# A change to a kernel

A Trainium2 kernel in raw Bass. Each change is traced through the code before it is run; then its result is given, and at the end why.

## The inputs

From the reference program:

~~~python
D_MODEL = 1024
BATCH = 1
SEQ = 256
DEPTH = 2
MEM_LEN = 256
HEAD_DIM = 64
SELF_WIDTH = 3 * D_MODEL // 4
N_MOBA_HEADS = SELF_WIDTH // HEAD_DIM
N_DIFF_HEADS = SELF_WIDTH // (2 * HEAD_DIM)
N_MEM_HEADS = 4
MEM_WIDTH = N_MEM_HEADS * HEAD_DIM
A_IN = 3 * SELF_WIDTH + MEM_WIDTH
B_IN = SELF_WIDTH + MEM_WIDTH
D_FF = 4 * D_MODEL
MOBA_BLOCK = 256
MOBA_TOPK = 3
Q_BLOCK = 128
MOBA_Q_CHUNK = 32
ROPE_THETA = 10000.0
EPS = 1e-6
NEG = -1e30
N_A_LAYERS = DEPTH // 2
N_B_LAYERS = DEPTH - N_A_LAYERS
DEPTH_2 = 1
CHUNK = 64
MIX_WIDTH = D_MODEL
A_WIDTH = MIX_WIDTH // 2
B_WIDTH = MIX_WIDTH - A_WIDTH
A_HEADS = A_WIDTH // HEAD_DIM
B_HEADS = B_WIDTH // HEAD_DIM
KV_LATENT = 128
IDX_HEADS = 4
IDX_DIM = 32
TOPK_MAX = 256
NUM_BUCKETS = 32
MAX_DISTANCE = 128
ROPE_BASE = 10000.0
RMS_EPS = 1e-6
GN_EPS = 1e-5
FFN_HIDDEN = ((-(-(8 * D_MODEL) // 3) + 255) // 256) * 256
IN_WIDTH = sum(IN_SIZES)
IN_OFFSETS = [int(o) for o in np.cumsum(IN_SIZES)[:-1]]
def setup_inputs(seed=0):
    out = dict(first_inputs(seed))
    for name, value in second_inputs(seed + 1).items():
        if name != "x":
            out[name + "_2"] = value
    return out
def setup_inputs(seed=0):
    import zlib
    import numpy as np
    out = dict(_drawn_inputs(seed))
    spreads = {}
    factors = {'a_lambda': 3.282,
     'a_mem_norm': 8.0,
     'kv_norm': 4.868,
     'b_norm_attn': 8.0,
     'b_mem_norm': 8.0,
     'q_norm_w_2': 8.0,
     'k_norm_w_2': 8.0,
     'kv_norm_w_2': 6.984,
     'rel_bias_2': 5.981,
     'ret_gn_w_2': 7.887,
     'ret_gn_b_2': 6.938,
     'norm2_w_2': 4.229}
    for name, (base, spread) in spreads.items():
        noise = np.random.default_rng([zlib.crc32(name.encode()), seed]).standard_normal(out[name].shape)
        drawn = base * np.exp(spread * noise) if base else spread * noise
        out[name] = __import__('jax').numpy.asarray(drawn.astype(out[name].dtype))
    for name, factor in factors.items():
        out[name] = (out[name] * factor).astype(out[name].dtype)
    return out
~~~

## The kernel

This version passes the check below. Parts that the changes do not touch are left out, as marked.

~~~python
from contextlib import ExitStack
import math
import numpy as np
import concourse.bass as bass
from concourse import mybir
F32 = mybir.dt.float32
F32R = mybir.dt.float32r
BF16 = mybir.dt.bfloat16
ACT = mybir.ActivationFunctionType
ALU = mybir.AluOpType
AX_X = mybir.AxisListType.X
P = 128
TOK = 256
NT = TOK // P
D = 1024
KT = D // P
DH = 64
COLS = 512
UK = 4
RING = 4
FRING = 3
AHEAD = 3
SELF = 768
DFF = 4096
CHUNKS = DFF // COLS
FFN = 2816
FCHUNK = 256
# ... lines 28 to 30 left out
NEG = -1e30
# ... lines 32 to 36 left out
Q_QB, Q_KA, Q_IK, Q_C = 16, 20, 21, 22
MAX8 = 8
LAM_INIT = 0.8 - 0.6 * math.exp(-0.3 * 0)
SCALE = DH ** -0.5
IDX_SCALE = 32 ** -0.5
IDX_W_SCALE = 4 ** -0.5
SMALL = 292
# ... lines 44 to 67 left out
    return out
class Step:
# ... lines 70 to 76 stand in the diff
        if len(cols) == 1:
# ... lines 78 to 80 left out
        else:
            at, parts = 0, []
# ... lines 83 to 91 left out
    STEPS = []
    count = Step()
# ... lines 94 to 100 stand in the diff
        st = Step()
        kinds[kind] = kinds.get(kind, -1) + 1
        st.kind, st.name = kind, f"{kind} {kinds[kind]}"
        STEPS.append(st)
        return st
    def program(engine):
        steps = list(STEPS)
        at = {st.name: st for st in STEPS}
# ... lines 109 to 113 left out
    with ctx:
        def sb(name, shape, dt=F32):
            return ctx.enter_context(nc.sbuf_tensor(name, shape, dt))
        def sem(name):
            return ctx.enter_context(nc.semaphore(name))
        raw = sb("raw", [P, RING, UK * COLS])
        whi = sb("whi", [P, RING, UK * COLS], F32R)
        wlo = sb("wlo", [P, RING, UK * COLS], F32R)
        x = sb("x", [P, NT, D])
        sets = [sb(f"set{i}", [P, KT, 2, TOK], F32R) for i in range(2)]
        set_hi, set_lo = ([s[:, :, part, :] for s in sets] for part in range(2))
        o_nat = sb("o_nat", [P, NT, D])
        zq = sb("zq", [P, 2, NT, COLS])
        rt = sb("rope_tmp", [P, 2, COLS])
        qk = sb("qk", [P, 24, TOK])
# ... lines 129 to 131 left out
        memkv = sb("memkv", [P, 2, COLS])
        rope1 = sb("rope1_sb", [P, NT, 4 * 32])
# ... lines 134 to 140 stand in the diff
        subln = sb("subln", [P, P])
        kvn = sb("kvn", [P, P])
# ... lines 143 to 145 left out
        selmask = sb("selmask", [P, NT, TOK], BF16)
# ... lines 147 to 157 left out
        score = [o_nat[:, 0, SMALL + 4:SMALL + 4 + P], e[:, 1, COLS - TOK:COLS]]
        work = wT[:, 1, COLS - TOK:COLS]
        btoep = [memkv[:, :, :].rearrange("p a b -> p (a b)").rearrange("p (h n) -> p h n", h=4),
# ... lines 161 to 165 left out
        lamrow = rt[:, 0, 0:256].rearrange("p (a b d) -> p a b d", a=2, b=2)
        lamprod = rt[:, 0, 256:384].rearrange("p (a d) -> p a d", a=2)
# ... lines 168 to 174 stand in the diff
            assert ncol[0] <= STATS, ncol
            return stat[:, ncol[0] - n:ncol[0]]
        pb = lambda n: ctx.enter_context(nc.psum_tensor(n, [P, 2, COLS], F32))
        Pp, Tp, Sp, Op = pb("proj"), pb("turn"), pb("score"), pb("outp")
        Pb, Tb, Sb, Ob = ([pair[:, i, :] for i in range(2)] for pair in (Pp, Tp, Sp, Op))
# ... lines 180 to 184 left out
        lo_done = sem("lo_done")
        mul_done = sem("mul_done")
# ... lines 187 to 192 left out
        s_full = sem("s_full")
        nmax_done = sem("nmax_done")
        exp_done = sem("exp_done")
# ... lines 196 to 198 left out
        o_evac = sem("o_evac")
        resid_done = sem("resid_done")
# ... lines 201 to 207 stand in the diff
        up_lo = sem("up_lo")
# ... lines 209 to 212 left out
        sel_done = sem("sel_done")
# ... lines 214 to 216 left out
        qn_done = sem("qn_done")
        qsq_done = sem("qsq_done")
        decayed = sem("decayed")
# ... lines 220 to 228 left out
        heads_zeroed = sem("heads_zeroed")
        consts_made = sem("consts_made")
# ... lines 231 to 235 left out
        bias_vec, bias_stored = sem("bias_vec"), sem("bias_stored")
# ... lines 237 to 246 left out
        def turn_operand(src, half, gains, ready, set_free, cols=None):
# ... lines 248 to 260 left out
        def multiply(u, lhs, k0, use, bank, start, stop, hold=False, tiles=range(NT)):
# ... lines 262 to 271 left out
        def half_around(action, us, h, lhs, use, bank="P"):
            done = multiply_around(action, us[h], lhs, UK * h, use, bank, h == 0, h == 1)
            split(us[h] + AHEAD)
            return done
        def evacuate(u, pieces, scale, slot_free=None, silu=False, bank="P"):
# ... lines 277 to 283 left out
        def rope_chunk(u, slot, table, scale, slot_free, bank="P"):
# ... lines 285 to 298 left out
        def turn_heads(src, blocks, pieces, ready):
            use = [t_use(), t_use()]
            for t in range(NT):
                st = add("turn_heads")
                st.t, st.src, st.blocks, st.pieces, st.ready, st.use = t, src, blocks, pieces, ready, use
            return use
# ... lines 305 to 320 stand in the diff
            count.o += 1
            f = free["O", n % 2]
            free["O", n % 2] = (o_evac, n + 1)
            return n, f
        ITEMS = []
        def scores(kind, pair, t, q, k, need):
# ... lines 327 to 332 left out
            if kind == "diff":
                both = (col(2), col(2)) if t == 0 else ITEMS[-1].both
# ... lines 335 to 344 stand in the diff
            it.w = count.w
# ... lines 346 to 360 left out
        def inverse_use(st, summed=True):
# ... lines 362 to 375 left out
        def statistics(src, ready, factor=None, kind="plain"):
# ... lines 377 to 398 left out
        def out_units(w, rows=(0, 512)):
            return [unit(w, r, [(c, COLS)]) for r in rows for c in (0, COLS)]
        def mul_chunk_half(us, h, lhs, uses, bank="P", mixed=()):
# ... lines 402 to 414 left out
        x1 = [half_around(lambda: turn_x(0, "a_norm_attn", 0), memA, 1, 1, m1[1])]
        def mem_pieces(slot):
# ... lines 417 to 423 stand in the diff
            return lambda t: (rope_done, 2 * r + t + 1)
        ev = evacuate(memA[1], mem_pieces(0), rs_mem)
# ... lines 426 to 433 left out
        mkA = turn_heads(zq[:, 0], [0, 1], mem_keys, chunk_ready(ev.chunk))[-1]
        zfree[0] = mkA + 1
# ... lines 436 to 442 stand in the diff
        def mem_item(p, t, qneed, kneed):
            return scores("mem", p, t, 6 + p, mk[:, p, :], max(qneed, kneed))
        def diff_item(h, t):
            return scores("diff", h, t, h, qk[:, 16 + h, :], h_use[h // 2])
        h_use = [turn_heads(zq[:, 1], [0, 1, 2, 3], qk_pieces(0), rope_ready(r0.rope))[-1]]
# ... lines 448 to 454 stand in the diff
        split(v0[0] + AHEAD)
# ... lines 456 to 459 left out
        ev = evacuate(v0[1], [((0, 512), lambda t: v[:, t, 0:512])], rs_x)
# ... lines 461 to 481 left out
            multiply(memB[h], 1, UK * h, mB[h], "P", h == 0, h == 1, hold=True, tiles=[t])
# ... lines 483 to 502 left out
        ev = evacuate(memB[1], mem_pieces(1), rs_mem, slot_free=zfree[1])
# ... lines 504 to 547 left out
        def mlp(w_up, w_down, hset, use0, r1, gain):
# ... lines 549 to 557 left out
            stt = statistics(x, (resid_done, r1.r + 2), kind="square")
# ... lines 559 to 567 stand in the diff
            count.up += 2 * CHUNKS
# ... lines 569 to 571 left out
        def mlp_end(base, gain, scale):
            ul = base + 4 * CHUNKS - 2
            mlp_step = STEPS[-1]
            uset, xset = mlp_step.uset, mlp_step.hset
# ... lines 576 to 582 left out
        sc, base = mlp(A["a_w_up"][0], A["a_w_down"][0], 1, uses_a, r, g_at("a_norm_mlp"))
        a0, r1, last = mlp_end(base, g_at("b_norm_attn"), sc)
# ... lines 585 to 596 left out
        evacuate(q1[1], [((0, 512), lambda t: zq[:, 1, t, :])], rs_b, slot_free=zfree[1])
        r1_ = rope(1, 256, rope1)
# ... lines 599 to 605 stand in the diff
        mul_chunk_half(k0, 1, 0, xk, mixed=(m[0], m[1]))
# ... lines 607 to 613 stand in the diff
        attend(m[0], memV); attend(m[1], memV); turn_weights(m[2]); turn_weights(m[3])
# ... lines 615 to 621 left out
        ev = evacuate(kv1[1], [((0, 256), lambda t: zq[:, 0, t, 0:256]), ((256, 512), lambda t: v[:, t, 0:256])],
                      rs_b, slot_free=zfree[0])
# ... lines 624 to 633 left out
        ev = evacuate(v1[1], [((0, 512), lambda t: v[:, t, 256:768])], rs_b)
# ... lines 635 to 644 left out
        (uses_a, r), _ = finish_attention(A["b_w_out"][0], c[8:12], o8, q0[1], 1, g_at("b_norm_mlp"), v_all,
                                          lambda: None)
        st = add("late_loads")
        st.o = count.o
        sc, base = mlp(A["b_w_up"][0], A["b_w_down"][0], 0, uses_a, r, g_at("b_norm_mlp"))
        a0, r1, last = mlp_end(base, g_at("norm1_w_2"), sc)
        w = A["w_in_2"][0]
        at = 512 + SMALL
# ... lines 653 to 665 left out
        ev = evacuate(sm[1], [((0, SMALL), lambda t: zs[:, t, :])], rs_2)
        small = add("small_norm")
        inverse_use(small)
        small.chunk, small.ss, small.rs = ev.chunk, col(2), col(2)
        mul_chunk_half(kb, 1, 0, xb, "S")
        rk = rope_chunk(kb[1], 1, rope2, rs_2, zfree[1], "S")
        mul_chunk_half(qb, 0, 0, xb, "O")
        INDEX_BLOCK = [8, 10, 9, 11]
# ... lines 674 to 680 stand in the diff
        def index_scores(t):
            n = P * (t + 1)
            per = COLS // n
# ... lines 684 to 686 left out
            for b in range(4 // per):
                count.dots += 1
                st.banks.append(s_use((dots_done, count.dots)))
# ... lines 690 to 699 stand in the diff
            st.o, st.o_free = o_use()
# ... lines 701 to 710 left out
            multiply(us[h], 0, UK * h, use[h], "P", h == 0, h == 1, hold=True, tiles=[t])
# ... lines 712 to 715 left out
        kava.use, kava.s, kava.ss, kava.rs = sn_use, s_use((kava_done, 1)), col(2), col(2)
        va_need = (kava_done, 1)
        step("index_sum", i0)
        step("shared_key_sum", kava)
# ... lines 720 to 726 stand in the diff
        select(i0, 0, 4)
        step("shared_key_norm", kava)
        qb_use = turn_heads(zq[:, 0], [0, 1, 2, 3], pairs(0, Q_QB, 4), rope_ready(rq.rope))[-1]
# ... lines 730 to 732 left out
        ev = evacuate(vb[1], [((0, 512), lambda t: v[:, t, 0:512])], rs_2)
# ... lines 734 to 750 left out
        ev = evacuate(qa[1], [((0, 512), lambda t: zq[:, 0, t, :])], rs_2, slot_free=zfree[0])
        qn = add("query_norm")
        inverse_use(qn)
        qn.chunk, qn.ss, qn.rs = ev.chunk, col(16), col(16)
        split(qa[1] + AHEAD)
        last = retention_out(3)
        group = add("group_center")
        inverse_use(group)
        group.o, group.mu, group.va, group.rs = last[1], col(16), col(16), col(16)
        step("query_scale", qn)
        tile(gb, 0, 0, xb)
        step("group_sum", group)
# ... lines 763 to 769 stand in the diff
        tile(gb, 1, 1, xb)
# ... lines 771 to 785 left out
        multiply(ua, 1, UK, o2, "P", True, False, hold=True, tiles=[0])
# ... lines 787 to 789 left out
        multiply(ua, 1, UK, o2, "P", True, False, hold=True, tiles=[1])
# ... lines 791 to 793 left out
        multiply(ub, 1, UK, o2, "S", True, False, hold=True, tiles=[0])
# ... lines 795 to 798 left out
        multiply(ub, 1, UK, o2, "S", True, False, hold=True, tiles=[1])
# ... lines 800 to 826 left out
        st = add("ffn")
        st.base, st.uset, st.hset, st.t0, st.hi0 = fbase, 1, 0, count.t, count.hi
        st.relu0, st.rs = count.relu2, rs_f
        st.freed = {b: [free[b, t] for t in range(NT)] for b in "PSO"}
        st = add("store")
        st.u, st.rs, st.r = len(UNITS) - 1, rs_f, count.resid
        N_UNITS = len(UNITS)
        slot, prev, fills = [], [], []
# ... lines 835 to 843 left out
        def shaped(buf, u):
            un = UNITS[u]
            return buf[:, slot[u], 0:un.nk * un.n].rearrange("p (k n) -> p k n", k=un.nk)
# ... lines 847 to 941 left out
        def _(pool):
            chain = [0]
            def behind(ins):
                chain[0] += 1
                ins.then_inc(pool_chain, 1)
                pool.wait_ge(pool_chain, chain[0])
# ... lines 948 to 956 left out
            def inverse_of_sums(st, dst, ss, n, eps=EPS):
                pool.wait_ge(sum_done, st.sum)
                inverse_rms(dst, ss, n, eps).then_inc(inverse_done, 1)
            for st in program("POOL"):
                if st.kind == "setup":
                    behind(pool.memset(ident[:], 0.0))
                    pool.affine_select(out=ident[:], in_=ident[:], compare_op=ALU.not_equal, fill=1.0, base=0,
                                       pattern=[[-1, P]], channel_multiplier=1).then_inc(consts_made, 1)
# ... lines 965 to 967 left out
                    pool.memset(identb[:], 0.0)
# ... lines 969 to 981 stand in the diff
                elif st.kind == "lambda":
                    pool.wait_ge(lam_done, 1)
                elif st.kind == "statistics":
                    pool.wait_ge(ss_done, st.sums + 1)
# ... lines 986 to 990 left out
                    if st.what == "final":
                        pool.wait_ge(ss_done, st.sums + 2)
                        behind(inverse_rms(st.r2, st.ss2, D))
                        pool.tensor_tensor(st.rs, st.rs, st.r2, ALU.mult).then_inc(rstd_done, 1)
# ... lines 995 to 1003 stand in the diff
                    inverse_of_sums(st, st.rs, st.ss, P)
# ... lines 1005 to 1008 left out
                elif st.kind == "group_gate":
# ... lines 1010 to 1014 left out
                    pool.wait_ge(*st.st.gate)
# ... lines 1016 to 1033 stand in the diff
                one = (lambda u: split_hi(u)) if isinstance(j, int) else (lambda u: split_hi_loop(u, j, peel, 4))
                one(u0)
                if peel:
                    act.wait_ge(mul_done, j * 8 + (2 * st.base + 4))
# ... lines 1038 to 1067 left out
            def silu(st, multiplied, bank=Pb):
                for t in range(NT):
                    act.wait_ge(mul_done, multiplied + (t + 1))
                    act.activation(zq[:, 1, t, 0:FCHUNK], bank[t][:, 0:FCHUNK], ACT.Silu, scale=st.rs.rs[:, t:t + 1])\
                       .then_inc(silu_done, 1)
            def biases(h):
                return bass.AP(bias_dram.tensor, h * 512, [[1, P], [512, 4], [1, TOK]])
# ... lines 1075 to 1081 stand in the diff
                    split_hi(st.u)
                elif st.kind == "square_sum":
                    st = st.st
                    act.wait_ge(*st.ready)
                    if st.src is mem_nat:
                        act.wait_ge(mem_landed[0], 16)
                    act.activation(junk[:, 0, :], st.src[:, 0, :], ACT.Square, accum_out=st.ss[:, 0:1]).then_inc(ss_done, 1)
                elif st.kind == "statistics":
                    act.activation(junk[:, 1, :], st.src[:, 1, :], ACT.Square, accum_out=st.ss[:, 1:2]).then_inc(ss_done, 1)
                elif st.kind == "normed_statistics":
                    act.wait_ge(x_normed, 1)
                    act.wait_ge(ss_done, st.st.sums + 1)
# ... lines 1094 to 1113 left out
                elif st.kind == "evacuate":
                    t = st.t
                    if t == 0:
                        act.wait_ge(rstd_done, st.scale.n_done)
                    act.wait_ge(mul_done, 2 * st.u + t + 1)
                    if st.slot_free and t == 0:
                        act.wait_ge(t_full, st.slot_free)
                    for i, ((a, b), dst) in enumerate(st.pieces):
                        ins = act.activation(dst(t), banks[st.bank][t][:, a:b], ACT.Silu if st.silu else ACT.Copy,
                                             scale=st.scale.rs[:, t:t + 1])
                    ins.then_inc(chunk_evac, 1)
                elif st.kind == "turn_heads":
# ... lines 1126 to 1133 stand in the diff
                    act.wait_ge(t_full, it.use + 1)
                    if it.before:
                        act.wait_ge(o_full, it.before.o + 1)
                    m = it.n * (1 if it.kind == "diff" else 2)
# ... lines 1138 to 1156 stand in the diff
                    if it.kind == "diff":
# ... lines 1158 to 1160 left out
                        act.activation(junk1[:], Ob[it.o % 2][:, 0:P], ACT.Square, accum_out=it.oss).then_inc(osq_done, 1)
                elif st.kind == "late_loads":
                    act.wait_ge(o_evac, st.o)
                    act.dma_start(fgb, A["final_norm"].partition_broadcast(P)).then_inc(late_landed, 16)
                elif st.kind == "bias_load":
                    act.wait_ge(mul_done, 2 * st.u + 2)
                    for i in range(2):
                        act.dma_start(btoep[i], biases(4 * i)).then_inc(bias_landed, 16)
# ... lines 1169 to 1211 left out
        def _(pe):
            def wait(pair):
                if pair is not None:
                    pe.wait_ge(*pair)
            def wait_turned(n):
                wait(turned(n - 1))
                wait(turned(n))
# ... lines 1219 to 1222 left out
            def half_unit(u, t, lhs, k0, out_, start, stop):
                n = UNITS[u].n
                wh, wl = shaped(whi, u), shaped(wlo, u)
                for k in range(UK):
                    ins = products(out_[:, 0:n], set_hi[lhs][:, k0 + k, tok(t)], set_lo[lhs][:, k0 + k, tok(t)],
                                   wh[:, k, :], wl[:, k, :], start and k == 0, stop and k == UK - 1)
                ins.then_inc(mul_done, 1)
# ... lines 1230 to 1244 left out
            def up_pair(u, h, q, hset, pair):
                wh, wl = shaped(whi, u), shaped(wlo, u)
                for i in range(2):
                    cols = slice((2 * q + i) * P, (2 * q + i + 1) * P)
                    for k in range(UK):
                        moving = sets[hset][:, UK * h + k, :, :].rearrange("p s n -> p (s n)")
                        pe.matmul(pair[:, i, :], wh[:, k, cols], moving, start=h == 0 and k == 0, stop=False)
                for i in range(2):
                    cols = slice((2 * q + i) * P, (2 * q + i + 1) * P)
                    for k in range(UK):
# ... lines 1255 to 1319 stand in the diff
            def ffn_down(st, u, k0, first, last, between=None):
                wh, wl = shaped(whi, u), shaped(wlo, u)
                for c, b in enumerate("SO"):
                    for t in range(NT):
                        if first:
                            wait(st.freed[b][t])
# ... lines 1326 to 1357 left out
            for st in program("PE"):
# ... lines 1359 to 1374 left out
                elif st.kind == "multiply":
# ... lines 1376 to 1379 left out
                    pe.wait_ge(lo_done, st.u + 1)
                    for t in st.tiles:
                        if st.start:
                            wait(st.freed[t])
                        half_unit(st.u, t, st.lhs, st.k0, banks[st.bank][t], st.start, st.stop)
                elif st.kind == "turn_heads":
                    t = st.t
                    n = st.use[t]
                    pe.wait_ge(*st.ready(t))
                    wait(turned(n - 2))
                    for i, b in enumerate(st.blocks):
# ... lines 1391 to 1416 stand in the diff
                        pe.wait_ge(w_done, it.w)
                    else:
                        pe.wait_ge(exp_done, it.exp + 1)
                    wait(turned(it.use - 2))
# ... lines 1421 to 1425 left out
                elif st.kind == "attend":
# ... lines 1427 to 1431 left out
                    O = Ob[it.o % 2]
# ... lines 1433 to 1461 left out
                elif st.kind == "index_scores":
                    wait_turned(st.use)
                    for b, (s, freed) in enumerate(st.banks):
# ... lines 1465 to 1469 left out
                        ins.then_inc(s_full, 1)
                elif st.kind == "shared_kv":
                    wait_turned(st.use)
                    s, freed = st.s
                    wait(freed)
                    for t in range(NT):
                        ins = pe.matmul(Sb[s % 2][:, tok(t)], qk[:, Q_C, tok(t)],
                                        wukv[:, :, :].rearrange("p a b -> p (a b)"), start=True, stop=True)
# ... lines 1478 to 1490 stand in the diff
                    wait(st.o_free)
# ... lines 1492 to 1510 left out
        def _(dve):
            chain = [0]
            def behind(ins):
                chain[0] += 1
                ins.then_inc(dve_chain, 1)
                dve.wait_ge(dve_chain, chain[0])
# ... lines 1517 to 1608 left out
            for st in program("DVE"):
# ... lines 1610 to 1657 left out
                elif st.kind == "statistics":
                    if st.what == "final":
# ... lines 1660 to 1662 left out
                        for t in range(NT):
# ... lines 1664 to 1676 stand in the diff
                    ins = dve.reciprocal(it.rs, it.rs)
# ... lines 1678 to 1685 left out
                elif st.kind == "attend":
                    it = st.it
                    O = Ob[it.o % 2][:, 0:P]
# ... lines 1689 to 1776 left out
                elif st.kind == "select":
# ... lines 1778 to 1783 left out
                    if r == TOPK // MAX8 - 1:
# ... lines 1785 to 1798 stand in the diff
                            if n > P:
                                ins = dve.tensor_scalar(dst[:, P:n], src[:, P:n], dec[:, a, 8 + h:9 + h], None,
                                                        ALU.mult)
                        ins.then_inc(decayed, 1)
# ... lines 1803 to 1851 left out
                        dve.scalar_tensor_tensor(out=xs, in0=bank_of["SO"[c]][t][:], scalar=st.rs.rs[:, t:t + 1],
                                                 in1=xs, op0=ALU.mult, op1=ALU.add).then_inc(resid_done, 1)
# ... lines 1854 to 1865 left out
~~~

## The check

Each version is built for the chip and then run in the instruction-level simulator with its race detector on. The run must end, and the outputs must be finite and agree with the reference within bounds. A version can fail by a data race, a semaphore race, a deadlock, NaN or inf, wrong values, a read of memory that it has not written, or a refusal by the build. The simulator fills memory that was never written with NaN and refuses most reads of bytes that still belong to an earlier tile.

## Change 1, to the kernel above

~~~diff
--- before.py
+++ after.py
@@ -70,7 +70,6 @@
     pass
 def build(nc, A, out):
     UNITS = []
-    BOTH = set()
     def unit(w, rows, cols, nk=UK):
         n = sum(c for _, c in cols)
         view = lambda r, k, c0, c: w[r:r + P * k, c0:c0 + c].rearrange("(k p) n -> p k n", p=P)
@@ -94,7 +93,7 @@
     count.t, count.hi, count.chunk, count.s, count.o, count.resid = 0, 0, 0, 0, 0, 0
     count.rstd, count.rope, count.exp, count.relu2, count.osq, count.ss = 0, 0, 0, 0, 0, 0
     count.decayed, count.w, count.dots, count.rope_read = 0, 0, 0, 0
-    count.up, count.inverse, count.sums, count.tile_steps = 0, 0, 0, 0
+    count.up, count.inverse, count.sums = 0, 0, 0
     free = {}
     kinds = {}
     def add(kind):
@@ -134,7 +133,7 @@
         rope2 = sb("rope2_sb", [P, NT, 4 * 32])
         ident = sb("ident", [P, P])
         identb = sb("identb", [P, P], BF16)
-        cmask = sb("cmask", [P, P], BF16)
+        cmask = sb("cmask", [P, 3, P], BF16)
         flip = sb("flip", [P, P])
         tri = sb("tri", [P, P])
         gcol = sb("gcol", [P, len(GAINS) * KT])
@@ -168,7 +167,6 @@
         onehot = e[0:32, 0, :]
         biasvec = e[0:8, 1, :]
         grow = [qk[0:len(group) * KT, 23 - i, 0:P] for i, group in enumerate((GAINS[:FIRST], GAINS[FIRST:]))]
-        headq = qk[:, 0:16, :].rearrange("p (b c) n -> p b c n", c=2)
         ncol = [0]
         def col(n):
             ncol[0] += n
@@ -201,7 +199,6 @@
         ss_done = sem("ss_done")
         rstd_done = sem("rstd_done")
         up_copied = sem("up_copied")
-        tile_steps = sem("tile_steps")
         up_added = sem("up_added")
         up_squared = sem("up_squared")
         up_hi = sem("up_hi")
@@ -305,16 +302,19 @@
         LOW, HIGH, ALL = slice(0, DH), slice(DH, P), slice(0, P)
         HALF = [LOW, HIGH]
         tok = lambda t: slice(t * P, (t + 1) * P)
-        def pairs(a, first, n):
-            return [(ALL, slice(a, a + n), lambda t: qk[:, first:first + n, tok(t)])]
-        def heads(a, first, n):
-            return [(LOW, slice(a, a + n), lambda t: headq[LOW, first:first + n, 0, tok(t)]),
-                    (HIGH, slice(a, a + n), lambda t: headq[HIGH, first:first + n, 1, tok(t)])]
+        def pairs(a, first, n, scale=1.0):
+            return [(ALL, slice(a, a + n), lambda t: qk[:, first:first + n, tok(t)], scale)]
         def s_use(release):
             n = count.s
             count.s += 1
             f = free["S", n % 2]
             free["S", n % 2] = release
+            return n, f
+        def both_s(release):
+            n = count.s
+            count.s += 2
+            f = [free["S", b] for b in range(2)]
+            free["S", 0] = free["S", 1] = release
             return n, f
         def o_use():
             n = count.o
@@ -335,10 +335,16 @@
                 it.both, it.oss, it.ors = both, both[0][:, t:t + 1], both[1][:, t:t + 1]
             it.exp = count.exp
             count.exp += 1
-            it.s, it.s_free = s_use((exp_done, it.exp + 1))
             ITEMS.append(it)
-            st = add("scores")
-            st.it = it
+            if len(ITEMS) % 2 == 0:
+                first = ITEMS[-2]
+                first.at, it.at = 0, first.n
+                st = add("scores")
+                st.items = [first, it]
+                st.s, st.s_free = both_s((exp_done, it.exp + 1))
+                for i in range(2):
+                    ex = add("exps")
+                    ex.it, ex.s, ex.last = st.items[i], st.s, it.i
             return it
         def mix(it):
             count.w += 1
@@ -417,7 +423,7 @@
             return [((0, 256), lambda t: zq[:, slot, t, 0:256]),
                     ((256, 512), lambda t: memkv[:, 1, t * 256:t * 256 + 256])]
         mk = memkv[:, 0, :].rearrange("p (b n) -> p b n", b=2)
-        mem_keys = [(ALL, slice(0, 2), lambda t: mk[:, :, tok(t)])]
+        mem_keys = [(ALL, slice(0, 2), lambda t: mk[:, :, tok(t)], 1.0)]
         def chunk_ready(ch):
             return lambda t: (chunk_evac, 2 * ch + t + 1)
         def rope_ready(r):
@@ -436,7 +442,7 @@
         add("lambda").lam = constants.lam
         r0 = rope_chunk(qk0[1], 1, rope1, rs_x, None, "O")
         mB.append(half_around(lambda: turn_mem("b_mem_norm", 1, 2 * memA[1] + 2), vm, 0, 0, x1[0]))
-        qk_pieces = lambda a: heads(0, a, 2) + pairs(2, 16 + a, 2)
+        qk_pieces = lambda a: pairs(0, a, 2, SCALE) + pairs(2, 16 + a, 2)
         mul_chunk_half(vm, 1, 0, x1)
         ev = evacuate(vm[1], [((0, 256), lambda t: v[:, t, 512:768]), ((256, 512), lambda t: zq[:, 0, t, 0:256])],
                       rs_x, slot_free=zfree[0])
@@ -448,7 +454,7 @@
         zfree[1] = h_use[0] + 1
         multiply(v0[0], 0, 0, x1[0], "P", True, False, hold=True, tiles=[0])
         d = [diff_item(0, 0), diff_item(0, 1)]
-        qm_use = turn_heads(zq[:, 0], [0, 1], heads(0, 6, 2), chunk_ready(ev.chunk))[-1]
+        qm_use = turn_heads(zq[:, 0], [0, 1], pairs(0, 6, 2, SCALE), chunk_ready(ev.chunk))[-1]
         zfree[0] = qm_use + 1
         multiply(v0[0], 0, 0, x1[0], "P", True, False, hold=True, tiles=[1])
         mix(d[0]); mix(d[1])
@@ -559,9 +565,7 @@
             up_first(base + 1, 1, [0, 1], use1)
             split(base + 1 + AHEAD)
             st = add("mlp")
-            st.base, st.hset, st.uset, st.up0, st.steps0 = base, hset, 1 - hset, count.up, count.tile_steps
-            count.tile_steps += 4 * (CHUNKS - 1)
-            BOTH.update(base + 4 + 4 * c for c in range(CHUNKS - 1))
+            st.base, st.hset, st.uset, st.up0 = base, hset, 1 - hset, count.up
             st.freed = [free["P", t] for t in range(NT)]
             st.w = (w_up, w_down)
             split_next[0] += 4 * (CHUNKS - 1)
@@ -599,7 +603,7 @@
         turn_kv = lambda h: turn_operand(x, h, [(g_at("kv_norm"), 0, UK * h)], (resid_done, r1.r + 2), 2 * last + 2)[-1]
         xk = [half_around(lambda: turn_kv(h), q0, h, 1, xb[h], "O") for h in range(2)]
         r0_ = rope_chunk(q0[1], 0, rope1, rs_b, zfree[0], "O")
-        qm_use = half_around(lambda: turn_heads(zq[:, 1], [0, 1, 2, 3], heads(0, 4, 4), rope_ready(r1_.rope))[-1],
+        qm_use = half_around(lambda: turn_heads(zq[:, 1], [0, 1, 2, 3], pairs(0, 4, 4, SCALE), rope_ready(r1_.rope))[-1],
                              k0, 0, 0, xk[0])
         zfree[1] = qm_use + 1
         m = [mem_item(0, 0, qm_use, mkB), mem_item(0, 1, qm_use, mkB)]
@@ -607,7 +611,7 @@
         r2_ = rope_chunk(k0[1], 1, rope1, rs_b, zfree[1])
         turn_weights(m[0]); turn_weights(m[1])
         m += [mem_item(1, 0, qm_use, mkB), mem_item(1, 1, qm_use, mkB)]
-        q_use = turn_heads(zq[:, 0], [0, 1, 2, 3], heads(0, 0, 4), rope_ready(r0_.rope))[-1]
+        q_use = turn_heads(zq[:, 0], [0, 1, 2, 3], pairs(0, 0, 4, SCALE), rope_ready(r0_.rope))[-1]
         zfree[0] = q_use + 1
         memV = (chunk_evac, 2 * memB_chunk + 2)
         mul_chunk_half(kv1, 0, 0, xk, mixed=(m[2], m[3]))
@@ -674,7 +678,7 @@
         index_q = lambda h: (lambda t: qk[32 * h:32 * h + 32, INDEX_BLOCK[h]:INDEX_BLOCK[h] + 1, tok(t)])
         def turn_small():
             return turn_heads(sn[:, :, :, :].rearrange("p t b n -> p t (b n)"), [0, 1, 2],
-                              [(slice(32 * h, 32 * h + 32), slice(0, 1), index_q(h)) for h in range(4)] +
+                              [(slice(32 * h, 32 * h + 32), slice(0, 1), index_q(h), 1.0) for h in range(4)] +
                               pairs(1, Q_IK, 2), lambda t: (sn_done, t + 1))[-1]
         sn_use = half_around(turn_small, qb, 1, 0, xb[1], "O")
         rq = rope_chunk(qb[1], 0, rope2, rs_2, zfree[0], "O")
@@ -690,10 +694,9 @@
             return st
         def retention_scores(p, after):
             st = add("retention_scores")
-            st.p, st.use, st.banks, st.after = p, max(kb_use, qb_use), [], after
-            for a in range(2):
-                count.decayed += 1
-                st.banks.append(s_use((decayed, count.decayed)))
+            st.p, st.use, st.after = p, max(kb_use, qb_use), after
+            count.decayed += 2
+            st.s, st.s_free = both_s((decayed, count.decayed))
         def retention_out(p):
             st = add("retention_out")
             st.p, st.need = p, vr_need
@@ -720,7 +723,7 @@
         tile(vb, 0, 1, xb)
         split(vb[0] + AHEAD)
         i1 = index_scores(1)
-        kb_use = turn_heads(zq[:, 1], [0, 1, 2, 3], heads(0, 4, 4), rope_ready(rk.rope))[-1]
+        kb_use = turn_heads(zq[:, 1], [0, 1, 2, 3], pairs(0, 4, 4), rope_ready(rk.rope))[-1]
         zfree[1] = kb_use + 1
         step("index_sum", i1)
         tile(vb, 1, 0, xb)
@@ -763,7 +766,7 @@
         tile(gb, 0, 1, xb)
         split(gb[0] + AHEAD)
         tile(gb, 1, 0, xb)
-        qa_use = turn_heads(zq[:, 0], [0, 1, 2, 3], heads(0, 0, 4), lambda t: (qn_done, t + 1))[-1]
+        qa_use = turn_heads(zq[:, 0], [0, 1, 2, 3], pairs(0, 0, 4, SCALE), lambda t: (qn_done, t + 1))[-1]
         zfree[0] = qa_use + 1
         st = add("gain_load")
         st.free = zfree[0]
@@ -969,13 +972,15 @@
                     behind(pool.memset(cmask[:], 0.0))
                     pool.affine_select(out=identb[:], in_=identb[:], compare_op=ALU.not_equal, fill=1.0, base=0,
                                        pattern=[[-1, P]], channel_multiplier=1).then_inc(consts_made, 1)
-                    pool.affine_select(out=flip[:], in_=flip[:], compare_op=ALU.not_equal, fill=1.0 / SCALE,
+                    pool.affine_select(out=flip[:], in_=flip[:], compare_op=ALU.not_equal, fill=1.0,
                                        base=1 - P, pattern=[[1, P]], channel_multiplier=1).then_inc(consts_made, 1)
-                    pool.affine_select(out=cmask[:], in_=cmask[:], compare_op=ALU.is_ge, fill=NEG, base=0,
-                                       pattern=[[-1, P]], channel_multiplier=1).then_inc(consts_made, 1)
+                    for b in (0, 2):
+                        ins = pool.affine_select(out=cmask[:, b, :], in_=cmask[:, b, :], compare_op=ALU.is_ge, fill=NEG,
+                                                 base=0, pattern=[[-1, P]], channel_multiplier=1)
+                    ins.then_inc(consts_made, 1)
                     pool.affine_select(out=tri[:], in_=tri[:], compare_op=ALU.is_ge, fill=0.0, base=0,
                                        pattern=[[1, P]], channel_multiplier=-1).then_inc(consts_made, 1)
-                    pool.memset(qk[:, 0:16, :], 0.0).then_inc(heads_zeroed, 1)
+                    pool.memset(qk[:, 8:12, :], 0.0).then_inc(heads_zeroed, 1)
                 elif st.kind == "constants":
                     pool.wait_ge(bias_vec, 1)
                     pool.dma_start(bias_dram, biasvec).then_inc(bias_stored, 16)
@@ -995,9 +1000,6 @@
                 elif st.kind == "diff_norm":
                     pool.wait_ge(osq_done, st.items[1].osq)
                     inverse_rms(st.ors, st.oss, P).then_inc(inverse_done, 1)
-                elif st.kind == "late_loads":
-                    pool.wait_ge(o_evac, st.o)
-                    pool.memset(qk[:, 0:16, :], 0.0).then_inc(heads_zeroed, 1)
                 elif st.kind == "query_norm":
                     inverse_of_sums(st, st.rs, st.ss, DH)
                 elif st.kind == "small_norm":
@@ -1016,18 +1018,16 @@
                     pool.tensor_tensor(y, y, zq[:, 1, 0, :], ALU.mult).then_inc(ob_done, 1)
         @block.scalar
         def _(act):
-            def consumed(u):
-                return 2 * u + (4 if u in BOTH else 2)
             def split_hi(u):
                 if u >= N_UNITS:
                     return
                 act.wait_ge(landed[slot[u]], 32 * fills[u])
                 if prev[u] is not None:
-                    act.wait_ge(mul_done, consumed(prev[u]))
+                    act.wait_ge(mul_done, 2 * prev[u] + 2)
                 act.activation(shaped(whi, u), shaped(raw, u), ACT.Copy).then_inc(hi_done, 1)
             def split_hi_loop(u, j, j0, per):
                 act.wait_ge(landed[slot[u]], j * 32 + (32 * fills[u] - 32 * j0))
-                act.wait_ge(mul_done, j * (2 * per) + (consumed(prev[u]) - 2 * per * j0))
+                act.wait_ge(mul_done, j * (2 * per) + (2 * prev[u] + 2 - 2 * per * j0))
                 act.activation(shaped(whi, u), shaped(raw, u), ACT.Copy).then_inc(hi_done, 1)
             def mlp_chunk(st, j, peel, last=False):
                 u0 = st.base + 2 + AHEAD + (4 * peel)
@@ -1075,7 +1075,6 @@
             banks = {"P": Pb, "S": Sb, "O": Ob}
             for st in program("ACT"):
                 if st.kind == "lambda":
-                    act.wait_ge(heads_zeroed, 1)
                     act.wait_ge(lam_sum, 1)
                     act.activation(st.lam[:, 2:4], st.lam[:, 0:2], ACT.Exp).then_inc(lam_exp, 1)
                 elif st.kind == "split":
@@ -1126,8 +1125,8 @@
                     n = st.use[st.t]
                     act.wait_ge(t_full, n + 1)
                     T = Tb[n % 2][:].rearrange("p (b n) -> p b n", b=4)
-                    for ps, bs, dst in st.pieces:
-                        ins = act.activation(dst(st.t), T[ps, bs, :], ACT.Copy)
+                    for ps, bs, dst, scale in st.pieces:
+                        ins = act.activation(dst(st.t), T[ps, bs, :], ACT.Copy, scale=scale)
                     ins.then_inc(t_evac[n % 2], 1)
                 elif st.kind == "turn_weights":
                     it = st.it
@@ -1138,19 +1137,18 @@
                     act.activation(wT[:, it.buf, 0:m], Tb[it.use % 2][:, 0:m], ACT.Copy)\
                        .then_inc(t_evac[it.use % 2], 1)
                 elif st.kind == "small_norm":
-                    act.wait_ge(heads_zeroed, 2)
-                elif st.kind == "scores":
+                    act.wait_ge(heads_zeroed, 1)
+                elif st.kind == "exps":
                     it = st.it
-                    act.wait_ge(nmax_done, it.i + 1)
+                    act.wait_ge(nmax_done, st.last + 1)
                     if it.i == 0:
                         act.wait_ge(bias_stored, 16)
                     if it.before:
                         act.wait_ge(t_full, it.before.use + 1)
                     for c in range(2):
                         dst = e[:, it.buf, c * it.n:(c + 1) * it.n]
-                        src = Sb[it.s % 2][:, c * it.n:(c + 1) * it.n]
-                        ins = act.activation(dst, src, ACT.Exp, bias=it.nm[:, c:c + 1], scale=SCALE,
-                                             accum_out=it.rs[:, c:c + 1])
+                        src = Sb[c][:, it.at:it.at + it.n]
+                        ins = act.activation(dst, src, ACT.Exp, bias=it.nm[:, c:c + 1], accum_out=it.rs[:, c:c + 1])
                     ins.then_inc(exp_done, 1)
                 elif st.kind == "attend":
                     it = st.it
@@ -1255,65 +1253,27 @@
                         ins = pe.matmul(pair[:, i, 0:TOK], wl[:, k, cols], set_hi[hset][:, UK * h + k, :],
                                         start=False, stop=h == 1 and k == UK - 1)
                 ins.then_inc(mul_done, 1)
-            def in_row_tiles(slots, run, start, ready, finished):
-                for n in range(4):
-                    ready(n)
-                    for both in zip(run(slots[n], HALF[0], start and n < 2, n >= 2),
-                                    run(slots[(n + 2) % 4], HALF[1], start and n < 2, n >= 2)):
-                        for operands, opens, closes in both:
-                            ins = pe.matmul(*operands, start=opens, stop=closes)
-                    finished(n, ins)
-            def up_tiles(u, h, hset, step, multiplied):
-                wh, wl = shaped(whi, u), shaped(wlo, u)
-                def run(slot, rows, start, last):
-                    q, i = slot
-                    cols, bank = slice((2 * q + i) * P, (2 * q + i + 1) * P), (Pp, Tp)[q][:, i, :]
-                    for k in range(UK):
-                        both = sets[hset][rows, UK * h + k, :, :].rearrange("p s n -> p (s n)")
-                        yield (bank, wh[rows, k, cols], both), start and k == 0, False
-                    for k in range(UK):
-                        yield (bank[:, 0:TOK], wl[rows, k, cols], set_hi[hset][rows, UK * h + k, :]), False, \
-                            last and h == 1 and k == UK - 1
-                def ready(n):
-                    if n >= 2:
-                        pe.wait_ge(tile_steps, step + (n - 1))
-                    elif h == 1:
-                        pe.wait_ge(mul_done, multiplied + (n + 1))
-                def finished(n, ins):
-                    ins.then_inc(tile_steps if n < 2 else mul_done, 1)
-                in_row_tiles([(0, 0), (1, 0), (0, 1), (1, 1)], run, h == 0, ready, finished)
-            def down_tiles(u, lhs, start, multiplied):
-                def run(slot, rows, start, last):
-                    c, t = slot
-                    wh, wl = shaped(whi, u + c), shaped(wlo, u + c)
-                    for k in range(UK):
-                        for m, (side, w) in enumerate(((set_hi, wh), (set_hi, wl), (set_lo, wh))):
-                            yield ((banks["SO"[c]][t][:], side[lhs][rows, UK + k, tok(t)], w[rows, k, :]),
-                                   start and k == 0 and m == 0, False)
-                def ready(n):
-                    if n >= 2:
-                        pe.wait_ge(mul_done, multiplied + (n - 1))
-                def finished(n, ins):
-                    ins.then_inc(mul_done, 1)
-                in_row_tiles([(0, 0), (0, 1), (1, 0), (1, 1)], run, start, ready, finished)
             def mlp_chunk(st, j, peel, first):
                 u0 = st.base + 2 + 4 * peel
-                step, multiplied = j * 4 + st.steps0, j * 8 + (2 * st.base + 4)
                 at = lambda base, per: j * per + (base - per * peel)
                 for h in range(2):
                     u = u0 + h
                     pe.wait_ge(lo_done, at(u + 1, 4))
-                    if h == 0 and first:
-                        for t in range(NT):
-                            wait(st.freed[t])
-                    elif h == 0:
-                        pe.wait_ge(up_added, j * 2 + (st.up0 + 2))
-                    up_tiles(u, h, st.hset, step + 2 * h, multiplied)
+                    for q, pair in enumerate((Pp, Tp)):
+                        if h == 0 and first and q == 0:
+                            for t in range(NT):
+                                wait(st.freed[t])
+                        elif h == 0 and not first:
+                            pe.wait_ge(up_added, j * 2 + (st.up0 + q + 1))
+                        up_pair(u, h, q, st.hset, pair)
                 pe.wait_ge(up_lo, j * 2 + (st.up0 + 2))
-                pe.wait_ge(lo_done, at(u0 + 4, 4))
-                if first:
-                    pe.wait_ge(up_added, st.up0 + 2)
-                down_tiles(u0 + 2, st.uset, first, multiplied + 4)
+                for c, b in enumerate("SO"):
+                    u = u0 + 2 + c
+                    pe.wait_ge(lo_done, at(u + 1, 4))
+                    if first:
+                        pe.wait_ge(up_added, st.up0 + 2 - c)
+                    for t in range(NT):
+                        half_unit(u, t, st.uset, UK, banks[b][t], first, False)
             def hidden_operand(st, j):
                 for n in range(st.t0, st.t0 + 2):
                     pe.wait_ge(t_evac[n % 2], j + (n // 2 + 1))
@@ -1391,26 +1351,34 @@
                         ins = pe.transpose(Tb[n % 2][:, i * P:(i + 1) * P], st.src[:, t, b * P:(b + 1) * P], ident[:])
                     ins.then_inc(t_full, 1)
                 elif st.kind == "scores":
-                    it = st.it
-                    wait_turned(it.need)
-                    wait(it.s_free)
-                    if it.kind == "idx":
-                        pe.wait_ge(sel_done, it.t + 1)
+                    wait_turned(max(it.need for it in st.items))
+                    for c in range(2):
+                        wait(st.s_free[c])
+                    kind = st.items[0].kind
+                    if kind == "idx":
+                        pe.wait_ge(sel_done, st.items[0].t + 1)
                         pe.wait_ge(bias_landed, 32)
-                    S = Sb[it.s % 2]
-                    for c in range(2):
-                        o = c * it.n
-                        ins = pe.matmul(S[:, o:o + it.n], headq[:, it.q, c, tok(it.t)], it.k[:, 0:it.n],
-                                        start=True, stop=it.kind == "mem")
-                        if it.kind == "idx":
-                            c0 = P - P * it.t
-                            pe.matmul(S[:, o:o + it.n], flip[:], btoep[it.pair // 2][:, 2 * it.pair % 4 + c, c0:c0 + it.n],
-                                      start=False, stop=False)
-                            ins = pe.matmul(S[:, o:o + it.n], identb[:], selmask[:, it.t, 0:it.n],
-                                            start=False, stop=True)
-                        elif it.kind != "mem":
-                            ins = pe.matmul(S[:, o + it.n - P:o + it.n], identb[:], cmask[:], start=False, stop=True)
-                    ins.then_inc(s_full, 1)
+                    opened = [False, False]
+                    def add_mask(c, dst, lhs, rhs):
+                        pe.matmul(dst, lhs, rhs, start=not opened[c], stop=False)
+                        opened[c] = True
+                    if kind in ("diff", "causal"):
+                        for c in range(2):
+                            add_mask(c, Sb[c][:, 0:3 * P], identb[:], cmask[:, :, :].rearrange("p b n -> p (b n)"))
+                    for it in st.items:
+                        for c in range(2):
+                            S = Sb[c][:, it.at:it.at + it.n]
+                            if kind == "idx":
+                                c0 = P - P * it.t
+                                add_mask(c, S, flip[:], btoep[it.pair // 2][:, 2 * it.pair % 4 + c, c0:c0 + it.n])
+                                add_mask(c, S, identb[:], selmask[:, it.t, 0:it.n])
+                    for i, it in enumerate(st.items):
+                        for c in range(2):
+                            ins = pe.matmul(Sb[c][:, it.at:it.at + it.n], qk[HALF[c], it.q, tok(it.t)],
+                                            it.k[HALF[c], 0:it.n], start=not opened[c], stop=i == 1)
+                            opened[c] = True
+                            if i == 1:
+                                ins.then_inc(s_full, 1)
                 elif st.kind == "turn_weights":
                     it = st.it
                     if it.kind == "diff":
@@ -1478,13 +1446,14 @@
                     ins.then_inc(s_full, 1)
                 elif st.kind == "retention_scores":
                     wait_turned(st.use)
-                    for a, (s, freed) in enumerate(st.banks):
-                        wait(freed)
-                        n = TOK - a * P
+                    for c in range(2):
+                        wait(st.s_free[c])
+                    for a in range(2):
                         for c in range(2):
-                            ins = pe.matmul(Sb[s % 2][:, c * n:(c + 1) * n], headq[:, 4 + st.p, c, tok(a)],
-                                            qk[:, Q_QB + st.p, a * P:TOK], start=True, stop=True)
-                        ins.then_inc(s_full, 1)
+                            ins = pe.matmul(Sb[c][:, a * TOK:a * P + TOK], qk[HALF[c], 4 + st.p, tok(a)],
+                                            qk[HALF[c], Q_QB + st.p, a * P:TOK], start=a == 0, stop=a == 1)
+                            if a == 1:
+                                ins.then_inc(s_full, 1)
                 elif st.kind == "retention_out":
                     pe.wait_ge(*st.need)
                     pe.wait_ge(decayed, 2 * st.p + 2)
@@ -1664,13 +1633,10 @@
                             ins = dve.scalar_tensor_tensor(out=x[:, t, :], in0=x[:, t, :], scalar=st.rs[:, t:t + 1],
                                                            in1=fgb, op0=ALU.mult, op1=ALU.mult)
                         ins.then_inc(x_normed, 1)
-                elif st.kind == "scores":
+                elif st.kind == "exps":
                     it = st.it
-                    dve.wait_ge(s_full, it.s + 1)
-                    S = Sb[it.s % 2][:, 0:2 * it.n].rearrange("p (c n) -> p c n", c=2)
-                    behind(dve.tensor_reduce(it.nm, S, AX_X, ALU.max))
-                    dve.tensor_scalar(it.nm, it.nm, -SCALE, None, ALU.mult)\
-                       .then_inc(nmax_done, 1)
+                    dve.wait_ge(s_full, st.s + 2)
+                    dve.tensor_reduce(it.nm, Sp[:, :, it.at:it.at + it.n], AX_X, ALU.max, negate=True).then_inc(nmax_done, 1)
                 elif st.kind == "mix":
                     it = st.it
                     dve.wait_ge(exp_done, it.exp + 1)
@@ -1785,14 +1751,14 @@
                         dve.tensor_scalar(selmask[:, t, 0:n], bufs[0], TAKEN, NEG, ALU.not_equal, ALU.mult)\
                            .then_inc(sel_done, 1)
                 elif st.kind == "retention_scores":
-                    for a, (s, _) in enumerate(st.banks):
-                        dve.wait_ge(s_full, s + 1)
+                    dve.wait_ge(s_full, st.s + 2)
+                    dve.wait_ge(*st.after)
+                    for a in range(2):
                         n = TOK - a * P
-                        dve.wait_ge(*st.after)
                         for c in range(2):
                             h = 2 * st.p + c
                             o = c * n
-                            dst, src = rt[:, a, o:o + n], Sb[s % 2][:, o:o + n]
+                            dst, src = rt[:, a, o:o + n], Sb[c][:, a * TOK:a * TOK + n]
                             ins = dve.scalar_tensor_tensor(out=dst[:, 0:P], in0=src[:, 0:P],
                                                            scalar=dec[:, a, 8 + h:9 + h], in1=tri[:], op0=ALU.mult,
                                                            op1=ALU.mult)
~~~

### Trace

1. Hunks in order.
 - `BOTH`, `count.tile_steps`, `tile_steps`, `headq` go.
 - `cmask` grows to `[P, 3, P]`.
 - `heads` becomes `pairs(..., scale)`; `both_s` takes both S banks.
 - `scores` emits one step per two items, plus two `exps` steps.
 - Query pieces land in qk 0..7, scaled by `SCALE`.
 - The retention steps use both S banks.
 - Pool: flip fill 1.0, cmask blocks 0 and 2, memset of `qk[:, 8:12]`, no `late_loads`.
 - ACT: `2 * prev[u] + 2`, pieces with scale, `exps`.
 - PE: MLP by `up_pair` and `half_unit`; scores with K=64 halves.
 - DVE: negated maximum, retention reads by bank.

2. MLP counts. The removed `up_tiles` raised `mul_done` only for n=2,3, twice per unit. `up_pair` ends in `ins.then_inc(mul_done, 1)` and runs for q=0,1, again twice. The old n=2 completed (0,1) and (0,0), both banks of Pp, and n=3 both banks of Tp; the new order is also Pp, then Tp. The old down phase gave 4 over two units; four `half_unit` calls give 4. A chunk keeps 8, matching `j * 8`.

3. Can ACT now overwrite a weight slot too early? The old down phase interleaved units u and u+1, hence the +4 in `consumed`. Now u finishes both t before u+1 starts, so 2u+2 means all reads of u are over. Matmuls complete in program order by the Trainium skill's TensorE page, so +2 is enough.

4. MLP bank reuse. At j=1, q=0 waits `up_added` for up0+3 and q=1 for up0+4. The preceding up chunk supplies those two increments. Whether DVE raises them in q order is in left-out lines; the `mul_done` order Pp, Tp suits it. For `first`, Tp had no wait before either: the old `ready` waited only at n>=2 or h==1, and those waits separated row tiles. The down phase waits up0+2 for S, and O follows it on the same queue. The removed `tile_steps` waits guarded half-row pieces in shared banks; no half-row piece remains in the MLP.

5. Score placement. A diff pair is t=0 with n=128 at 0 and t=1 with n=256 at 128, ending at 384. cmask blocks are causal, zero, causal, so columns 0:128 are causal, 128:256 free, 256:384 causal. This fits t=1, whose last 128 keys are diagonal. A memory pair with n=256 each ends at 512, exactly one bank.

6. Written bits. For diff, the 384-column mask opens each bank with start=True, then products add. For memory, item 0 has start=True and clears the bank's bits; item 1 at 256:512 has start=False on clear bits and overwrites. For idx the first mask opens, the second item's first mask meets clear bits, and later ones add. The PSUM page's zero region is the whole bank on the quadrants written, here all four, so one opening per bank is the right count.

7. Row tiles. Could the two halves collide in a bank? c=0 uses rows 0:64 into `Sb[0]`, c=1 rows 64:128 into `Sb[1]`, in both scores and retention. Neither half touches the other's bank. The 128-row masks share rows with each half, so they are not disjoint row tiles running side by side with them. Operands of each product start at the same partition, 0 or 64.

8. S accounting. Scores at s=0 wait for both banks, raise `s_full` once per c at i==1, and DVE waits s+2. The first increment alone cannot meet it. Retention raises two at a==1, also read through s+2. `both_s` advances by 2 and keeps the parity that `s_use` needs. The release is the second item's `exp_done`, and ACT does the two items in order, so both banks are drained.

9. ACT against DVE in one bank. Both items share a bank, so ACT exponentiating item 0 while DVE reduces item 1 would collide. ACT waits `nmax_done` for `st.last + 1`, the second item's index, before either exponential. That separates the reads.

10. Could ACT wait for ever on a partner not yet issued? The printed items come in twos before their consumers: `d = [diff_item(0, 0), diff_item(0, 1)]`, `m = [...]`, `m += [...]`. `it.before` asks for turns of the preceding pair, placed earlier here (`turn_weights(m[0]); turn_weights(m[1])` before `m +=`). No cycle appears in printed lines.

11. idx waits only `sel_done` for `st.items[0].t + 1`. With the two items at t=0 and t=1 this would be short by one for selmask tile 1; with two head pairs of one t it is right. The lines creating idx items are left out, so neither reading is proved. The offsets work for equal n too: 0 and 256 at t=1.

12. Scale. SCALE is 64 ** -0.5 = 0.125, a power of two, so scaling q early keeps the mantissas. `ACT.Exp` loses its scale, DVE negates the maximum without scaling, flip goes from 1/SCALE to 1. Diff, memory, layer-B and `qa_use` queries receive SCALE; retention's kb keeps 1, and retention has no softmax. These agree. `tensor_reduce` reads one PSUM view of two banks and writes `[P, 2]`, the same shape as before.

13. qk blocks. Layer A queries go to 0..5 and 6,7; layer B writes 4..7 and 0..3, and memory reads 6+p. In the second part kb is at 4..7, read as `4 + st.p`, and qa at 0..3. Full pairs fill all 128 partitions, and each product contracts only its 64, so zeroed halves are not needed. The shared key and mk are read in both halves, as the old 128-row form did.

14. Index queries still contract beside other heads' partitions and need zeros in 8..11. `pool.memset(qk[:, 8:12, :], 0.0)` writes them, and ACT `small_norm` waits `heads_zeroed` 1. No printed new destination touches 8..15, so the second memset is no longer needed on the printed lines. The lambda wait guarded ACT writes to the zeroed blocks; its writes to 0..7 no longer overlap the memset.

15. Retention. a=0 uses columns 0:256, a=1 uses 256:384; DVE reads `a * TOK:a * TOK + n` with n=256 and 128. They match. `decayed` still rises once per a, agreeing with `count.decayed += 2` and PE's `2 * st.p + 2`. The `after` wait precedes the loop, where the first trip had it anyway.

16. Pool setup. `behind` completes the cmask memset before the two selects; they write separate blocks, and the increment stays on the last, so `consts_made` keeps its total. cmask grows from 256 to 768 bytes, 512 bytes per partition. Several buffers are left out, so the space total cannot be formed.

17. Weighing. No certain fault is found. The riskiest new access is the shared-bank read of `Sb[c]` by ACT, closed by `act.wait_ge(nmax_done, st.last + 1)`. The remaining doubts are the idx pairing against `sel_done` (a possible race) and space. The forecast is a pass.

Verdict before the run: it passes the check (chance of passing: 82 in 100).

### Result

The version passed the check.

## Why change 1 passed

A near version failed with a data race:

~~~text
PsumBankConflict: PSUM bank conflict (core 0): Activation READ(score) and the earlier DVE READ(score) both use PSUM bank 4, partitions 0-31, and nothing orders them: the earlier instruction is DVE instruction #52 and engine Activation is only synchronized with DVE instructions through #51.
Prior Instruction I-6022 : DVE TensorReduce wait:S[s_full]>=5 out=[dt.float32@stat_set+21:[[340, 128], [1, 2]]] in=[dt.float32@score_set+128:[[1024, 128], [512, 2], [1, 256]]] op=AluOpType.max axis=AxisListType.X negate=True  update:S[nmax_done]++1
[cut]
~~~

From that version to this one:

~~~diff
--- before.py
+++ after.py
@@ -345,5 +345,5 @@
                 for i in range(2):
                     ex = add("exps")
-                    ex.it, ex.s = st.items[i], st.s
+                    ex.it, ex.s, ex.last = st.items[i], st.s, it.i
             return it
         def mix(it):
@@ -1141,5 +1141,5 @@
                 elif st.kind == "exps":
                     it = st.it
-                    act.wait_ge(nmax_done, it.i + 1)
+                    act.wait_ge(nmax_done, st.last + 1)
                     if it.i == 0:
                         act.wait_ge(bias_stored, 16)
~~~

The riskiest place is the new sharing of both score banks by two items. Each `exps` step reduces its own columns with `dve.tensor_reduce(it.nm, Sp[:, :, it.at:it.at + it.n], ...)` across both banks, while ACT exponentiates from `Sb[c][:, it.at:it.at + it.n]`. Different columns give no safety: the skill's PSUM page says two engines must not access one bank and quadrant together, reads against reads included.

`ex.last` holds the index of the pair's second item, and `act.wait_ge(nmax_done, st.last + 1)` makes ACT wait until both reductions have finished.

The near version waited `it.i + 1`. For the first item that is met by the first reduction alone. Its message shows the second item's reduction, DVE #52, reading 256 columns from offset 128 in two banks. ACT was synchronized only through #51, likely the first item's reduction, and its read in bank 4 was likely that item's exponential. The two `diff` items have widths 128 and 256, which fits offset 128.

The other end of the sharing also holds. PE waits for both `st.s_free` entries, released at the second item's `exp_done`. DVE waits `s_full` for `st.s + 2`, so both banks' last products are complete before any reduction.

On a chip. No chip run of this version is shown, and a pass in the simulator leaves that open.

The trace in hindsight. The forecast was right. Step 9 decided it, naming the very conflict that the near version met. In step 8 `s=0` is an illustrative value: the message's wait is 5, so that pair has `st.s` 3. The rule still holds, since both banks are waited for whatever the parity. Steps 4, 10, 11 and 16 leaned on left-out lines: DVE's order of `up_added`, what `it.before` names, how idx items are paired, and the space total. The pass settles these for the checker: no deadlock, no reported race on `selmask`, and the buffers fit. It does not print the idx pairing itself.

To carry over. When a change packs two work items into the same PSUM banks and quadrants, check that an engine reading the first item's columns waits for the other engine's reads of the second item too, or that those reads wait for it. The ordering must cover the bank and quadrant, even when both accesses are reads of different columns.
